# A change to a kernel

A Trainium2 kernel in raw Bass. Each change is traced through the code before it is run; then its result is given, and at the end why.

## The inputs

From the reference program:

~~~python
D_MODEL = 2048
BATCH = 1
SEQ = 256
DEPTH = 2
CHUNK = 64
EPS = 1e-6
M_HEADS = 8
M_DV = D_MODEL // 2 // M_HEADS
M_DK = M_DV // 2
M_CONV = 4
G_HEADS = 4
G_DV = D_MODEL // 2 // G_HEADS
G_DK = G_DV // 2
G_RANK = 16
G_TAU = 16.0
S5_GROUP = 16
S5_GROUPS = D_MODEL // S5_GROUP
S5_STATE = 64
D_FF = ((8 * D_MODEL) // 3 + 127) // 128 * 128
FFN_CONV = 3
M_QK = M_HEADS * M_DK
M_V = M_HEADS * M_DV
G_QK = G_HEADS * G_DK
G_V = G_HEADS * G_DV
SPLITS = (M_QK, M_QK, M_V, M_V, M_HEADS, M_HEADS, G_QK, G_QK, G_V, G_V, G_RANK)
SPLIT_IDX = tuple(np.cumsum(SPLITS)[:-1].tolist())
IN_WIDTH = sum(SPLITS)
MIX_WIDTH = M_V + G_V
N_EVEN = (DEPTH + 1) // 2
N_ODD = DEPTH // 2
kernel_name = "hybrid_mlstm_gla_s5_streaming_encoder"
~~~

The reference program's inputs, by name, type and shape:

~~~text
x: float32 [1, 256, 2048]
norm_mix: float32 [2, 2048]
norm_ffn: float32 [2, 2048]
ffn_w_up: float32 [2, 2048, 11008]
ffn_conv_w: float32 [2, 3, 11008]
ffn_conv_b: float32 [2, 11008]
ffn_w_down: float32 [2, 5504, 2048]
norm_final: float32 [2048]
w_in: float32 [1, 2048, 6176]
m_conv_w: float32 [1, 4, 1024]
m_conv_b: float32 [1, 1024]
m_b_igate: float32 [1, 8]
m_b_fgate: float32 [1, 8]
m_head_norm: float32 [1, 1024]
g_w_gate: float32 [1, 16, 512]
g_b_gate: float32 [1, 512]
g_head_norm: float32 [1, 1024]
w_out: float32 [1, 2048, 2048]
s5_lambda_re: float32 [1, 128, 64]
s5_lambda_im: float32 [1, 128, 64]
s5_log_dt: float32 [1, 128]
s5_b_re: float32 [1, 128, 64, 16]
s5_b_im: float32 [1, 128, 64, 16]
s5_c_re: float32 [1, 128, 16, 64]
s5_c_im: float32 [1, 128, 16, 64]
s5_d: float32 [1, 2048]
s5_w_glu: float32 [1, 2048, 2048]
s5_b_glu: float32 [1, 2048]
~~~

## The kernel

This version passes the check below. Parts that the changes do not touch are left out, as marked.

~~~python
import math
from contextlib import ExitStack, contextmanager
import concourse.bass as bass
from concourse import mybir
P = 128
D = 2048
L = 256
KT = D // P
FF = ((8 * D) // 3 + P - 1) // P * P
FT = FF // P
EPS = 1e-6
M_HEADS, M_DV, M_DK = 8, 128, 64
G_HEADS, G_DV, G_DK, G_RANK, G_TAU = 4, 256, 128, 16, 16.0
HEADS = M_HEADS + G_HEADS
G_ROW = 32
ROWS = G_ROW + HEADS
S5_P, S5_N = 16, 64
S5_G = D // S5_P
PAIRS = S5_G // 2
# ... lines 20 to 30 left out
IN_TILES = 49
B_IN, B_OUT = 0, 2 * IN_TILES
# ... lines 33 to 50 left out
for _name, _n in (("g_mix0", KT), ("g_ffn0", KT), ("g_mix1", KT), ("g_ffn1", KT), ("g_final", KT),
                  ("up0", FT * 8), ("up1", FT * 8), ("mconv", 8 * 5), ("b_i", 1), ("b_f", 1),
                  ("b_g", G_HEADS), ("g_mhead", M_HEADS), ("g_ghead", 2 * G_HEADS), ("s5_d", KT),
                  ("b_glu", KT), ("gqk_scale", 2 * G_HEADS),
# ... lines 55 to 73 left out
def hybrid_encoder(nc, t, out):
    f32, f32r, i32, u32 = mybir.dt.float32, mybir.dt.float32r, mybir.dt.int32, mybir.dt.uint32
    ACT, ALU = mybir.ActivationFunctionType, mybir.AluOpType
    V, A, G, TE = nc.vector, nc.scalar, nc.gpsimd, nc.tensor
    MUL, ADD, SUB, MAX, MIN = ALU.mult, ALU.add, ALU.subtract, ALU.max, ALU.min
    ctx = ExitStack()
    with ctx:
# ... lines 81 to 85 left out
        s5_c = nc.dram_tensor("s5_c", [KT, P, 2 * 4 * T5 * S5_P], f32, kind="Internal").ap()
        s5_t = nc.dram_tensor("s5_t", [KT, P, T5 * S5_P * T5], f32, kind="Internal").ap()
# ... lines 88 to 93 left out
        with ExitStack() as phase:
            def ph(name, shape, dt=f32):
                return phase.enter_context(nc.sbuf_tensor(name, shape, dt))
            bc_in = ph("bc_in", [P, 2, 2, 4, 2, S5_P])
            pt = ph("pt", [P, 2, 4, 2, T5 * S5_P])
            cp = ph("cp", [P, 2, 2, 4, T5 * S5_P])
            bbar = ph("bbar", [P, 2, 4, 2, S5_P])
            k_win = ph("k_win", [P, T5, S5_P, T5])
# ... lines 102 to 106 left out
        ident = sb("ident", [P, P])
# ... lines 108 to 124 left out
        rtmp = sb("rtmp", [P, 2, PAIRS])
        r_step = sb("r_step", [P, PAIRS])
        steps = sb("steps", [P, T5, 2, S5_P, T5])
        skip = sb("skip", [P, KT, S5_P])
        hb_glu = sb("hb_glu", [P, KT])
        with ExitStack() as phase:
            gqk = ph("gqk", [P, 2 * G_HEADS, L])
# ... lines 132 to 135 left out
            decay = ph("decay", [P, G_HEADS, L])
            xk = ph("xk", [P, 2, G_HEADS, L])
            at = ph("at", [P, G_HEADS, 3, P])
            masks = ph("masks", [P, 7, P])
# ... lines 140 to 148 left out
        with ExitStack() as phase:
            p_op = ph("p_op", [P, SLOTS, 4 * 2, S5_N])
            rot = ph("rot", [P, SLOTS, 2, 4, C5])
            t_op = ph("t_op", [P, SLOTS, 4, T5 * S5_P])
            c_op = ph("c_op", [P, SLOTS, 2 * 4, T5 * S5_P])
# ... lines 154 to 161 left out
        ones_l = ones[:, 0:1].broadcast_to([P, L])
        sq = cgv[:, :, :].rearrange("p a b -> p (a b)")
        flat = ut[:, :, :, :].rearrange("p a b t -> p (a b t)")
        rows = flat[0:M_HEADS, 2 * L:].rearrange("p (a t) -> p a t", t=L)
# ... lines 166 to 176 left out
        neg_m, exp_m = sqt[0:HEADS, :], ssq[0:M_HEADS, :]
# ... lines 178 to 199 left out
        hi_done, lo_done, block_used = sem("hi_done"), sem("lo_done"), sem("block_used")
        tile_read = sem("tile_read")
        low_done, conv_new = sem("low_done"), sem("conv_new")
        gate_new, glu_new = sem("gate_new"), sem("glu_new")
        consts_ready, masks_ready = sem("consts_ready"), sem("masks_ready")
# ... lines 205 to 214 left out
        s5_dt_new, s5_cq_new = sem("s5_dt_new"), sem("s5_cq_new")
        s5_b_new, s5_pt_new, s5_bd_new = sem("s5_b_new"), sem("s5_pt_new"), sem("s5_bd_new")
        bc_full = [sem("bc_full0"), sem("bc_full1")]
        s5_dma_p, s5_dma_t = sem("s5_dma_p"), sem("s5_dma_t")
        s5_dma_c = [sem("s5_dma_c0"), sem("s5_dma_c1")]
        rot_new, rot_whole, rot_out = sem("rot_new"), sem("rot_whole"), sem("rot_out")
        z_done, neg2_new, ln_done, lf_new = sem("z_done"), sem("neg2_new"), sem("ln_done"), sem("lf_new")
        rows_new, em_new, a_turned, a_t_new = sem("rows_new"), sem("em_new"), sem("a_turned"), sem("a_t_new")
        v_staged, v_copied = sem("v_staged"), sem("v_copied")
        gla_x, gla_e, gla_qk = sem("gla_x"), sem("gla_e"), sem("gla_qk")
        gla_mm, gla_copied = sem("gla_mm"), sem("gla_copied")
        nm_bc, xe_new, e_new, e_masked = sem("nm_bc"), sem("xe_new"), sem("e_new"), sem("e_masked")
        s_done, st_new, num_done, num_read = sem("s_done"), sem("st_new"), sem("num_done"), sem("num_read")
        rows_done, dd_new, root_rows = sem("rows_done"), sem("dd_new"), sem("root_rows")
        rr_new, rr_bc = sem("rr_new"), sem("rr_bc")
        mix_new, mixh_new, mixl_new = sem("mix_new"), sem("mixh_new"), sem("mixl_new")
        dd_square, gated_new = sem("dd_square"), sem("gated_new")
        us_new, u_out, uk_new = sem("us_new"), sem("u_out"), sem("uk_new")
        u_in = [sem(f"u_in{x}") for x in range(KT // 2)]
        p_full, c_full, t_full, rot_full = ([sem(f"{x}_full{s}") for s in range(SLOTS)] for x in ("p", "c", "t", "rot"))
        x_zero = sem("x_zero")
        x_done, x_read, in_new = sem("x_done"), sem("x_read"), sem("in_new")
        r_new, q_new, xo_new = sem("r_new"), sem("q_new"), sem("xo_new")
        y_done, yg_pair = sem("y_done"), sem("yg_pair")
        ys_in = [sem(f"ys_in{x}") for x in range(len(Y_PARTS))]
        glh_new, gll_new = sem("glh_new"), sem("gll_new")
        def place(b0, n, j):
            return (b0 + j) % RING, (b0 + j) // RING + 1, n // RING
        def act_split(a, b0, n, i, js):
            for j in js:
                s, first, per = place(b0, n, j)
                a.wait_ge(raw_full[s], 16 * first + 16 * per * i)
                if b0 + j >= RING or not isinstance(i, int):
                    a.wait_ge(block_used, b0 + j - RING + 1 + n * i)
                A.activation(hi[:, s, :], raw[:, s, :], ACT.Copy).then_inc(hi_done, 1)
        def dve_split(v, b0, n, i, js):
            for j in js:
                s, _, _ = place(b0, n, j)
                v.wait_ge(hi_done, b0 + j + 1 + n * i)
                V.tensor_tensor(lo[:, s, :], raw[:, s, :], hi[:, s, :].bitcast(f32),
                                SUB).then_inc(lo_done, 1)
        def pe_tile(p, b0, n, i, j0, q, q_i, blocks, x2, ready):
            bank = acc[q % 2]
            if q >= 2:
                p.wait_ge(tile_read, q - 1 + q_i)
            k, total = 0, sum(blocks)
            for m, nk in enumerate(blocks):
                s, _, _ = place(b0, n, j0 + m)
                p.wait_ge(lo_done, b0 + j0 + m + 1 + n * i)
                ready(k + nk)
                for x in range(nk):
                    w = slice(x * P, x * P + P)
                    if k == 0:
                        TE.matmul(bank[:, :], hi[:, s, w], x2[:, k, :, :], start=True, stop=False)
                        last = TE.matmul(bank[:, L:], lo[:, s, w], x2[:, k, 0, :], start=False, stop=False)
                    else:
                        TE.matmul(bank[:, L:], lo[:, s, w], x2[:, k, 0, :], start=False, stop=False)
                        last = TE.matmul(bank[:, :], hi[:, s, w], x2[:, k, :, :], start=False,
                                         stop=k == total - 1)
                    k += 1
                last.then_inc(block_used, 1)
        def low_half(a, q, used, **kw):
            a.wait_ge(block_used, used)
            A.activation(lowt[:, q % 2, :], acc[q % 2][:, L:], ACT.Copy, **kw).then_inc(low_done, 1)
        def joined(v, q, low):
            v.wait_ge(low_done, low)
            return V.tensor_tensor(sumt[:, q % 2, :], acc[q % 2][:, 0:L], lowt[:, q % 2, :], ADD)
        def pool_squares(g, chain, n, q0, new=tile_read):
            g.wait_ge(new, q0 + 1)
            chain(G.tensor_tensor(ssq[:, :], h[:, 0, :], h[:, 0, :], MUL))
            for i in range(1, KT - 1):
                g.wait_ge(new, q0 + 1 + i)
                chain(G.tensor_tensor(sqt[:, :], h[:, i, :], h[:, i, :], MUL))
                ins = G.tensor_tensor(ssq[:, :], ssq[:, :], sqt[:, :], ADD)
                if i < KT - 2:
                    chain(ins)
            ins.then_inc(ssq_ready, 1)
            g.wait_ge(ssq_ready, n - 1)
        def pe_norm(p, n):
            p.wait_ge(ssq_ready, n - 1)
            p.wait_ge(last_square, n - 1 if n < 3 else n - 2)
            for x in range(L // P):
                TE.matmul(pb[5][:, x:x + 1], ssq[:, x * P:(x + 1) * P], ones[:, 0:1], start=True, stop=False)
                last = TE.matmul(pb[5][:, x:x + 1], sqt_root[:, x * P:(x + 1) * P], ones[:, 0:1], start=False, stop=True)
            last.then_inc(norm_sum, 1)
            pe_norm_wide(p, n)
        def pe_norm_wide(p, n):
# ... lines 302 to 313 left out
        def dve_diag(v, chain, n):
            v.wait_ge(norm_root, n)
            chain(V.reciprocal(rstd_t[:, :], root_t[:, :]))
            for x in range(L // P):
                last = V.tensor_scalar(rstd[:, x * P:(x + 1) * P], ident[:, :], rstd_t[:, x:x + 1], None, MUL)
# ... lines 319 to 336 left out
        def dve_low(v, n, g):
            v.wait_ge(xh_new, 8 * (n - 1) + g + 1)
            V.tensor_tensor(xl[:, 2 * g:2 * g + 2, :], ut_pair(g),
                            xh[:, 2 * g:2 * g + 2, :].bitcast(f32), SUB).then_inc(xl_new, 1)
# ... lines 341 to 346 left out
        def _(sp):
# ... lines 348 to 352 left out
            def fetch(b0, n, i, j, src, width):
                s, _, _ = place(b0, n, j)
                if b0 + j >= RING or not isinstance(i, int):
                    sp.wait_ge(lo_done, b0 + j - RING + 1 + n * i)
                sp.dma_start(raw[:, s, 0:width], src).then_inc(raw_full[s], 16)
            def fetch_columns(name, b0, blocks, base=0):
                w = t[name]
                for j in range(4):
                    fetch(b0, 4, 0, j, w[base + j, :, :], BW)
                with sp.Fori(1, blocks // 4) as i:
                    for j in range(4):
                        fetch(b0, 4, i, j, w[base + 4 * i + j, :, :], BW)
            def fetch_down(name, b0, before=None, start=0):
                w = t[name]
                def pair(i):
                    for m in range(2):
                        first = isinstance(i, int) and i == 0 and m == 0
# ... lines 370 to 381 left out
            def load_bc(i, s):
                kt = 2 * i + s
                if isinstance(i, int):
# ... lines 385 to 388 left out
                for part, name in enumerate(("s5_b", "s5_c")):
                    sp.dma_start(bc_in[:, s, part, :, :, :].rearrange("p m a n -> p (m a n)"),
                                 t[name][:, bass.ds(kt * 4 * 2 * S5_P, 4 * 2 * S5_P)]).then_inc(bc_full[s], 16)
            for j in range(2):
                fetch(B_IN, 4, 0, j, t["w_in"][j, :, :], BW)
            fetch_columns("w_in", B_IN + 2, 2 * (IN_TILES - 1), 2)
# ... lines 395 to 432 left out
            for kt in range(SLOTS):
                load_p(kt)
                load_rot(kt)
            freed(3)
            load_u(0)
            load_u(1)
            for kt in range(SLOTS):
                load_t(kt)
                load_c(kt)
                load_u(kt + 2)
            load_u(6)
            load_u(7)
            for kt in range(SLOTS, SLOTS + 3):
                load_p(kt)
            for kt in range(SLOTS, KT):
                if kt + 3 < KT:
                    load_p(kt + 3)
                load_rot(kt)
                load_t(kt)
                load_c(kt)
                if kt in (8, 11):
                    fetch(B_GLU, 4, 0, kt // 3, w[kt // 3, :, :], BW)
            with sp.Fori(1, KT // 2) as i:
                for j in range(4):
                    fetch(B_GLU, 4, i, j, w[4 * i + j, :, :], BW)
            fetch_columns("up1", B_UP1, 4 * FT)
            fetch_down("down1", B_DN1)
            for q in range(4):
                sp.wait_ge(fin_new, q + 1)
                sp.dma_start(out[:, 4 * q:4 * q + 4, :], fin[:, 4 * q:4 * q + 4, :]).then_inc(out_sem, 16)
            sp.wait_ge(out_sem, 64)
        @block.gpsimd
        def _(g):
            chain = Chain(g, pool_chain)
            chain(G.memset(ident[:, :], 0.0))
            chain(G.affine_select(out=ident[:, :], in_=ident[:, :], compare_op=ALU.not_equal, fill=1.0,
                                  base=0, pattern=[[-1, P]], channel_multiplier=1))
            chain(G.memset(strip[:, :], 0.0))
            chain(G.memset(strip[:, HEADS - 1:HEADS], 1.0))
            G.memset(ones[:, :], 1.0).then_inc(consts_ready, 1)
# ... lines 473 to 478 stand in the diff
            G.memset(zv(6)[:, 1, :], 0.0)
            chain(G.tensor_tensor(z(6), lam[:, 0, :], z(5), MUL))
            chain(G.tensor_tensor(z(7), lam[:, 1, :], z(5), MUL))
            G.tensor_scalar(zv(6)[:, 0, :], z(6), -100.0, 80.0, MAX, MIN)
            chain(G.tensor_scalar(z(1), z(7), 1.0 / (2 * math.pi), MAGIC, MUL, ADD))
            chain(G.tensor_scalar(z(1), z(1), MAGIC, None, SUB))
            for part in TWO_PI:
                chain(G.tensor_scalar(z(12), z(1), -part, None, MUL))
                chain(G.tensor_tensor(z(7), z(7), z(12), ADD))
            HALVINGS = 8
            chain(G.tensor_scalar(zv(6), zv(6), 2.0 ** -HALVINGS, None, MUL))
            for v in range(2):
                ins = G.tensor_scalar(zv(7)[:, v, :], z(7), 2.0 ** -HALVINGS, None, MUL)
            chain(ins)
            def cmul(o, x, y, tmp):
                G.tensor_tensor(o[0], x[0], y[0], MUL)
                G.tensor_tensor(tmp[0], x[1], y[1], MUL)
                G.tensor_tensor(o[1], x[0], y[1], MUL)
                chain(G.tensor_tensor(tmp[1], x[1], y[0], MUL))
                G.tensor_tensor(o[0], o[0], tmp[0], SUB)
                chain(G.tensor_tensor(o[1], o[1], tmp[1], ADD))
            zz, ztmp = (zv(6), zv(7)), (zv(12), zv(13))
            q, w = (zv(8), zv(9)), (zv(10), zv(11))
            G.tensor_scalar(zv(8), zv(6), 1.0 / 8, 1.0, MUL, ADD)
            chain(G.tensor_scalar(zv(9), zv(7), 1.0 / 8, None, MUL))
            for k in range(7, 1, -1):
                cmul(w, zz, q, ztmp)
                G.tensor_scalar(zv(8), zv(10), 1.0 / k, 1.0, MUL, ADD)
                chain(G.tensor_scalar(zv(9), zv(11), 1.0 / k, None, MUL))
            cmul(w, zz, q, ztmp)
            cur, nxt = w, q
            for _ in range(HALVINGS):
                G.tensor_scalar(zv(14), cur[0], 2.0, None, ADD)
# ... lines 512 to 517 stand in the diff
            G.memset(powers[:, :, 0, 0], 1.0)
            G.memset(powers[:, :, 0, 1], 0.0)
            G.tensor_scalar(power(1)[0], full[0], 1.0, None, ADD)
            G.tensor_scalar(power(1)[1], full[1], 1.0, None, MUL)
            G.tensor_scalar(rho[:, 1, 0, :], turn[0], 1.0, None, ADD)
            G.tensor_scalar(rho[:, 1, 1, :], turn[1], 1.0, None, MUL)
            chain(G.tensor_scalar(z(18), lam[:, 1, :], -1.0, None, MUL))
            cmul((z(19), z(20)), full, (lam[:, 0, :], z(18)), ztmp)
            G.tensor_tensor(coef[:, 0, :], z(19), z(17), MUL)
            G.tensor_tensor(coef[:, 1, :], z(20), z(17), MUL)
            for k in range(2, T5 + 1):
                cmul(power(k), power(k - 1), power(1), ztmp)
            unit = tuple((rho[:, v, 0, :], rho[:, v, 1, :]) for v in range(2))
            cmul(unit[0], unit[1], unit[1], ztmp)
            cmul(unit[1], unit[0], unit[0], ztmp)
            G.tensor_tensor(z(12), power(T5)[0], unit[1][0], MUL)
# ... lines 534 to 570 stand in the diff
                G.affine_select(out=v, in_=v, compare_op=ALU.is_ge, fill=0.0, base=0,
                                pattern=[[0, 2], [1, P]], channel_multiplier=-1).then_inc(e_masked, 1)
            def turns(n, m0, m1):
                pr = slice(m0, m1)
                w = rot_t[:, :, :].rearrange("p a b -> p (a b)")[:, 0:4 * (m1 - m0) * n].rearrange(
                    "p (x m c) -> p x m c", x=4, c=n)
                gr, gi = (rho[:, 0, part, pr].unsqueeze(2).broadcast_to([P, m1 - m0, n]) for part in range(2))
                c, s = rot_c[:, pr, MID:MID + n], rot_s[:, pr, MID:MID + n]
                G.tensor_tensor(w[:, 0], c, gr, MUL)
                G.tensor_tensor(w[:, 1], s, gi, MUL)
                G.tensor_tensor(w[:, 2], c, gi, MUL)
                chain(G.tensor_tensor(w[:, 3], s, gr, MUL))
                G.tensor_tensor(rot_c[:, pr, MID + n:MID + 2 * n], w[:, 0], w[:, 1], SUB)
                return G.tensor_tensor(rot_s[:, pr, MID + n:MID + 2 * n], w[:, 2], w[:, 3], ADD)
            def next_unit():
                gr, gi = rho[:, 0, 0, :], rho[:, 0, 1, :]
                G.tensor_tensor(rtmp[:, 0, :], gr, gr, MUL)
                G.tensor_tensor(rtmp[:, 1, :], gi, gi, MUL)
                chain(G.tensor_tensor(rho[:, 1, 1, :], gr, gi, MUL))
                G.tensor_tensor(gr, rtmp[:, 0, :], rtmp[:, 1, :], SUB)
                chain(G.tensor_scalar(gi, rho[:, 1, 1, :], 2.0, None, MUL))
            g.wait_ge(mixl_new, 4)
            G.memset(rot_c[:, :, MID], 1.0)
            G.memset(rot_s[:, :, MID], 0.0)
            for part, x in enumerate((rot_c, rot_s)):
                G.tensor_scalar(x[:, :, MID + 1], rho[:, 1, part, :], 1.0, None, MUL)
                ins = G.tensor_scalar(rho[:, 0, part, :], rho[:, 1, part, :], 1.0, None, MUL)
            chain(ins)
            for n in (2, 4, 8):
                next_unit()
                chain(turns(n, 0, PAIRS))
            for i in range(KT - 1):
                g.wait_ge(tile_read, Q_OUT + 1 + i)
                chain(G.tensor_tensor(sqt[:, :], h[:, i, :], h[:, i, :], MUL))
                if i == 0:
                    chain(G.tensor_scalar(ssq[:, :], sqt[:, :], 1.0, None, MUL))
                else:
                    ins = G.tensor_tensor(ssq[:, :], ssq[:, :], sqt[:, :], ADD)
                    if i < KT - 2:
                        chain(ins)
# ... lines 611 to 628 left out
            def input_powers(kt):
# ... lines 630 to 636 left out
                fr, fi = (coef[:, part, pairs].unsqueeze(2).broadcast_to([P, 4, S5_P]) for part in range(2))
# ... lines 638 to 640 left out
                G.tensor_tensor(bbar[:, s, :, 0, :], bb[:, 0], bb[:, 1], SUB)
                G.tensor_tensor(bbar[:, s, :, 1, :], bb[:, 2], bb[:, 3], ADD).then_inc(s5_b_new, 1)
                g.wait_ge(s5_b_new, kt + 1)
                for part in range(2):
                    for d in range(2):
                        ins = G.tensor_tensor(
                            pq_pt[:, d], bbar[:, s, :, d, :].unsqueeze(3).broadcast_to([P, 4, S5_P, T5]),
                            pow_in[:, pairs, :, (part + d) % 2].unsqueeze(2).broadcast_to([P, 4, S5_P, T5]), MUL)
                    chain(ins)
                    o = pt[:, s, :, part, :].rearrange("p m (c r) -> p m c r", c=S5_P)
                    ins = G.tensor_tensor(o, pq_pt[:, 0], pq_pt[:, 1], ADD if part else SUB)
# ... lines 652 to 674 left out
            for kt in range(KT):
# ... lines 676 to 679 left out
                for a in range(2):
                    ins = G.tensor_tensor(xo[o][:, 2 * a:2 * a + 2, :, 1:], qq[:, o, :, :, 0:C5 - 1],
                                          rot[:, s, a, :, 0:C5 - 1].unsqueeze(1).broadcast_to([P, 2, 4, C5 - 1]), MUL)
                chain(ins)
                G.tensor_tensor(xo[o][:, 0, :, 1:], xo[o][:, 0, :, 1:], xo[o][:, 3, :, 1:], SUB).then_inc(xo_new, 1)
# ... lines 685 to 687 left out
        def _(a):
# ... lines 689 to 692 left out
            act_split(a, B_IN, 4, 0, range(LEAD))
# ... lines 694 to 696 left out
            act_split(a, B_IN, 4, 0, range(LEAD, 2 * LEAD))
            act_split(a, B_IN + 4, 4, 0, range(2))
            low_half(a, 1, B_IN + 4, scale=col("gqk_scale", 0))
            act_split(a, B_IN + 4, 4, 0, range(2, 4))
            a.wait_ge(neg2_new, 1)
            A.activation(xk[:, 0, :, :], xk[:, 0, :, :], ACT.Exp)
            chain(A.activation(rows[:, 2, :], rows[:, 2, :], ACT.Exp))
            A.activation(xk[:, 0, :, :], xk[:, 0, :, :], ACT.Ln, bias=col("one"))
            A.activation(rows[:, 2, :], rows[:, 2, :], ACT.Ln, bias=col("one", n=M_HEADS)).then_inc(ln_done, 1)
            low_half(a, 2, B_IN + 6, scale=col("gqk_scale", 1))
            with a.Fori(1, 4) as i:
                for m in range(2):
                    act_split(a, B_IN + 4, 4, i, range(2 * m, 2 * m + 2))
                    low_half(a, 1 + m, B_IN + 4 + 2 * m + 4 * i,
# ... lines 711 to 714 left out
            def conv_tile(i, m):
                act_split(a, B_IN + 20, 4, i, range(2 * m, 2 * m + 2))
                if m == 1:
                    tanh_of_conv(i, 0)
                elif not isinstance(i, int):
                    tanh_of_conv(i - 1, 1)
                low_half(a, 9 + m, B_IN + 20 + 2 * m + 4 * i)
            conv_tile(0, 0)
            conv_tile(0, 1)
            with a.Fori(1, 4) as i:
                conv_tile(i, 0)
                conv_tile(i, 1)
            tanh_of_conv(3, 1)
            a.wait_ge(rows_new, 1)
            A.activation(exp_m, rows[:, 4, :], ACT.Exp, scale=-2.0).then_inc(em_new, 1)
            for i in range(8):
                act_split(a, B_IN + 36, 4, i, range(2))
                a.wait_ge(gla_x, i + 1)
                A.activation(xk[:, i % 2, :, :], xk[:, i % 2, :, :], ACT.Exp,
                             scale=1.0 / G_TAU).then_inc(gla_e, 1)
                act_split(a, B_IN + 36, 4, i, range(2, 4))
                if i % 2 == 1:
                    g = i // 2
                    a.wait_ge(block_used, B_IN + 34 + V_BLOCKS * (g + 1))
# ... lines 739 to 753 left out
            for k in range(16):
                b = B_IN + 68 + 2 * k
# ... lines 756 to 857 left out
            def store_u(i):
                a.wait_ge(us_new, 2 * i + 2)
                if not (isinstance(i, int) and i == 0):
# ... lines 861 to 863 left out
            def diagonal(i, s):
                kt = 2 * i + s
                a.wait_ge(s5_b_new, kt + 1)
                if not isinstance(i, int):
                    a.wait_ge(s5_kt_turned, kt - 1)
                for two in range(2):
                    r = slice(S5_N * two, S5_N * (two + 1))
                    ins = A.activation(bd[r, s, :, :, S5_P * two:S5_P * (two + 1)], bbar[r, s, :, :, :], ACT.Copy)
                ins.then_inc(s5_bd_new, 1)
            def store_p_t(i, s):
                kt = 2 * i + s
                a.wait_ge(s5_kt_turned, kt + 1)
                if not (isinstance(i, int) and kt == 0):
# ... lines 877 to 880 left out
                k = pb[2][:, 0:S5_P * T5].rearrange("p (c r) -> p c r", r=T5)
# ... lines 882 to 891 left out
            def down_and_store(i, m):
                act_split(a, B_DN0 + LEAD, 12, i, range(6 * m, 6 * m + 2))
                first = isinstance(i, int)
# ... lines 895 to 907 left out
            def steps_of(kt):
                if kt >= 2:
                    a.wait_ge(q_new, kt - 1)
                A.activation(rdat[:, kt % 2, :, 1:], r_step[:, 4 * kt:4 * kt + 4].unsqueeze(2).broadcast_to(
# ... lines 912 to 917 left out
            def move_y(x):
                k0, k1 = Y_PARTS[x]
                a.wait_ge(yg_pair, k1 // 2)
                for m in range(4):
                    a.dma_start(ych[2 * S5_P * m:2 * S5_P * (m + 1), k0 // 4, :, k0 % 4:k0 % 4 + k1 - k0, :]
# ... lines 923 to 967 left out
        def _(v):
# ... lines 969 to 971 left out
            chain(V.tensor_scalar(z(0), lam[:, 2, :], -87.3, 88.0, MAX, MIN))
            chain(V.tensor_scalar(z(1), z(0), 1.0 / math.log(2.0), MAGIC, MUL, ADD))
            chain(V.tensor_scalar(z(1), z(1), MAGIC, None, SUB))
# ... lines 975 to 981 left out
            chain(V.tensor_tensor(x_sq[:, 0], x_sq[:, 0], x_sq[:, 1], ADD))
            for q in (2, 3):
                v.wait_ge(sq_new, q + 1)
                chain(V.tensor_tensor(x_sq[:, 0], x_sq[:, 0], x_sq[:, q], ADD))
            chain(V.tensor_tensor(x_sq[:, 0, 0:2], x_sq[:, 0, 0:2], x_sq[:, 0, 2:4], ADD))
            V.tensor_tensor(ssq[:, :], x_sq[:, 0, 0, :], x_sq[:, 0, 1, :], ADD).then_inc(first_sum, 1)
            dve_split(v, B_IN, 4, 0, range(1))
            v.wait_ge(params_in, 16)
            dve_diag(v, chain, 1)
            chain(V.tensor_scalar(z(3).bitcast(i32), z(1), 127.0, None, ADD))
            chain(V.tensor_scalar(z(4).bitcast(i32), z(3).bitcast(i32), 23, None, ALU.logical_shift_left))
            chain(V.tensor_tensor(z(5), z(2), z(4), MUL))
            chain(V.tensor_tensor(z(16), lam[:, 0, :], lam[:, 0, :], MUL))
            chain(V.tensor_tensor(z(21), lam[:, 1, :], lam[:, 1, :], MUL))
            chain(V.tensor_tensor(z(16), z(16), z(21), ADD))
            V.reciprocal(z(17), z(16)).then_inc(s5_dt_new, 1)
            dve_spread(v, 1)
            dve_scaled(v, 1, "g_mix0", lambda: dve_split(v, B_IN, 4, 0, range(1, LEAD)))
            dve_split(v, B_IN, 4, 0, range(LEAD, 2 * LEAD))
            v.wait_ge(block_used, 2)
            V.tensor_scalar(rows[:, 0, :], acc[0][0:8, 0:L], col("b_i", n=8), None, ADD)
            V.tensor_scalar(rows[:, 1, :], acc[0][32:40, 0:L], col("b_f", n=8), None, ADD)
            V.tensor_scalar(glr, acc[0][64:80, 0:L], 1.0, None, MUL).then_inc(tile_read, 1)
            dve_split(v, B_IN + 4, 4, 0, range(2))
            def gqk_tile(i, m):
                v.wait_ge(low_done, 1 + m + 2 * i)
                V.scalar_tensor_tensor(gqk[:, bass.ds(2 * i + m, 1), :].squeeze(1), acc[(1 + m) % 2][:, 0:L],
                                       par[:, bass.ds(COLS["gqk_scale"] + 2 * i + m, 1)],
                                       lowt[:, (1 + m) % 2, :], MUL, ADD).then_inc(tile_read, 1)
            gqk_tile(0, 0)
            v.wait_ge(z_done, 1)
            for x in range(G_HEADS):
                ins = V.tensor_scalar(xk[:, 1, x, :], pb[x // 2][:, (x % 2) * L:(x % 2) * L + L],
                                      col("b_g", x), None, ADD)
            chain(ins)
            chain(V.scalar_tensor_tensor(xk[:, 0, :, :], xk[:, 1, :, :], -1.0, xk[:, 1, :, :], MUL, MIN))
            V.scalar_tensor_tensor(rows[:, 2, :], rows[:, 1, :], -1.0, rows[:, 1, :], MUL, MIN).then_inc(neg2_new, 1)
            dve_split(v, B_IN + 4, 4, 0, range(2, 4))
            gqk_tile(0, 1)
            with v.Fori(1, 4) as i:
# ... lines 1022 to 1039 stand in the diff
                x = sumt[:, q % 2, :]
                chain(V.tensor_scalar(o[:, :], x, par[:, bass.ds(base + taps - 1, 1)],
                                      par[:, bass.ds(base + taps, 1)], MUL, ADD))
                for d in range(1, taps):
                    ins = V.scalar_tensor_tensor(o[:, d:L], x[:, 0:L - d],
                                                 par[:, bass.ds(base + taps - 1 - d, 1)], o[:, d:L],
                                                 MUL, ADD)
                    if d < taps - 1:
                        chain(ins)
                ins.then_inc(conv_new, 1)
            def silu(i, m):
# ... lines 1051 to 1065 stand in the diff
            silu(3, 1)
            def value_half(g):
                v.wait_ge(block_used, B_IN + 34 + V_BLOCKS * (g + 1))
                banks = pb[4:6] if g % 2 == 0 else acc
                V.tensor_scalar(vals[:, 0, 4 * P * g:4 * P * (g + 1)], banks[0][:, :], 1.0, None,
                                MUL).then_inc(v_staged, 1)
            V.memset(at[:, :, :, :], 0.0)
            def gla_scale(m):
                s, n = m % 2, P >> m
                v.wait_ge(gla_e, m + 1)
                xv = xk[:, s, :, :].rearrange("p h (j a w) -> p (h j) a w", a=2, w=n)
                qv = gqk[:, 0:4, :].rearrange("p h (j a w) -> p (h j) a w", a=2, w=n)
                kv = gqk[:, 4:8, :].rearrange("p h (j a w) -> p (h j) a w", a=2, w=n)
                V.tensor_tensor(xv[:, :, 0, :], xv[:, :, 0, :], kv[:, :, 0, :], MUL)
                V.tensor_tensor(xv[:, :, 1, :], xv[:, :, 1, :], qv[:, :, 1, :], MUL).then_inc(gla_qk, 1)
            def gla_copy(m):
                v.wait_ge(gla_mm, m + 1)
                s = m % 2
                if m == 0:
                    V.tensor_scalar(at[:, :, 1, :], pb[0][:, :].rearrange("p (h t) -> p h t", h=4), 1.0,
                                    None, MUL).then_inc(gla_copied, 1)
                    return
                if m == 1:
                    v.wait_ge(masks_ready, 1)
                v.wait_ge(gla_copied, m)
                mask = (masks[:, m - 1, :] if m < 8 else ident[:, :]).bitcast(u32)
                for x in range(2):
                    ins = V.copy_predicated(at[:, 2 * x:2 * x + 2, 0::2, :],
                                            mask.unsqueeze(1).unsqueeze(1).broadcast_to([P, 2, 2, P]),
                                            pb[2 * s + x][:, :].rearrange("p (h a t) -> p h a t", h=2, a=2))
                ins.then_inc(gla_copied, 1)
            for i in range(8):
                dve_split(v, B_IN + 36, 4, i, range(2))
                if i == 0:
                    v.wait_ge(a_turned, 1)
                    V.tensor_scalar(a_t[:, :, :], pb[3][:, 0:2 * M_HEADS].rearrange("p (a b) -> p a b", a=2),
                                    1.0, None, MUL).then_inc(a_t_new, 1)
                gla_scale(i)
                dve_split(v, B_IN + 36, 4, i, range(2, 4))
                if i >= 2:
# ... lines 1106 to 1108 left out
            def exponents(m):
                s = m % 2
                v.wait_ge(nm_bc, m + 1)
                V.tensor_scalar(xe[:, s, 0:2, :].rearrange("p a t -> p (a t)"), pb[s][:, 0:L],
                                a_t[:, 0, m:m + 1], 0.0, ADD, MIN)
                V.tensor_scalar(xe[:, s, 2, :], pb[s][:, P:L], a_t[:, 1, m:m + 1], 0.0, ADD,
                                MIN).then_inc(xe_new, 1)
# ... lines 1116 to 1130 left out
            def mixed(x):
# ... lines 1132 to 1135 left out
                else:
                    r = pb[5 if x < 6 else 2][:, x % 2 * L:x % 2 * L + L].unsqueeze(1).broadcast_to([P, 2, L])
                V.scalar_tensor_tensor(nt[:, 2 * x:2 * x + 2, :], nt[:, 2 * x:2 * x + 2, :], 0.5, r,
                                       MUL, MUL).then_inc(mix_new, 1)
            def mix_low(q):
                v.wait_ge(mixh_new, q + 1)
                V.tensor_tensor(xl[:, 4 * q:4 * q + 4, :], nt[:, 4 * q:4 * q + 4, :],
                                xh[:, 4 * q:4 * q + 4, :].bitcast(f32), SUB).then_inc(mixl_new, 1)
            for k in range(16):
                dve_split(v, B_IN + 68 + 2 * k, 4, 0, range(2))
# ... lines 1146 to 1155 left out
                if k == 13:
                    v.wait_ge(dd_square, 1)
                    v.wait_ge(em_new, 1)
                    chain(V.scalar_tensor_tensor(dd, exp_m, 1e30, dd, MIN, MAX))
# ... lines 1160 to 1186 left out
            dve_split(v, B_OUT + LEAD, 4, 0, range(1))
# ... lines 1188 to 1191 left out
            dve_split(v, B_OUT + LEAD, 4, 0, range(1, 2))
# ... lines 1193 to 1198 left out
            dve_split(v, B_OUT + LEAD, 4, 0, range(2, 4))
            residual_tile(0, 1, Q_OUT, B_OUT + 4)
            with chain.loop(1, KT // 2, 2) as i:
                for m in range(2):
                    dve_split(v, B_OUT + LEAD, 4, i, range(2 * m, 2 * m + 2))
                    residual_tile(i, m, Q_OUT, B_OUT + 2 * m + 2 + 4 * i)
            def ffn(b_up, b_dn, q_up, q_dn, n, layer, gain):
                dve_last_square(v, *((tile_read, Q_OUT + KT) if layer == 0 else (glu_new, KT)))
                dve_split(v, b_up + LEAD, 4, 0, range(0, 1))
                dve_norm(v, chain, n)
                dve_scaled(v, 2 + layer, gain, lambda: dve_split(v, b_up + LEAD, 4, 0, range(1, 2)))
# ... lines 1210 to 1214 left out
                def low(i):
                    v.wait_ge(ah_new, layer * FT + 1 + i)
                    V.tensor_tensor(al[:, bass.ds(i, 1), :], th[:, 1:2, :],
                                    ah[:, bass.ds(i, 1), :].bitcast(f32), SUB).then_inc(al_new, 1)
                def up_pair(i, first):
                    if not first:
                        dve_split(v, b_up + LEAD, 4, i, range(0, 2))
# ... lines 1222 to 1224 left out
                    dve_split(v, b_up + LEAD, 4, i, range(2, 4))
# ... lines 1226 to 1239 left out
                else:
                    def down(i, js):
                        for m in range(2):
                            dve_split(v, b_dn + LEAD, 12, i, js[m])
# ... lines 1244 to 1247 left out
            def output_products(i, s, part):
                kt = 2 * i + s
                cr, ci = bc_in[:, s, 1, :, 0, :], bc_in[:, s, 1, :, 1, :]
                for d, (x, y) in enumerate(((cr, 2 * part), (ci, 1 - part))):
                    last = V.tensor_tensor(
                        pq_cp[:, d], x.unsqueeze(3).broadcast_to([P, 4, S5_P, T5]),
                        powers[:, bass.ds(4 * kt, 4), 0:T5, y].unsqueeze(2).broadcast_to([P, 4, S5_P, T5]), MUL)
                last.then_inc(s5_cq_new, 1)
            def output_sum(i, s, part):
                o = cp[:, s, part, :, :].rearrange("p m (c r) -> p m c r", c=S5_P)
                return V.tensor_tensor(o, pq_cp[:, 0], pq_cp[:, 1], SUB)
            def down_and_form(i, s):
                kt = 2 * i + s
                first = isinstance(i, int)
                dve_split(v, B_DN0 + LEAD, 12, i, range(6 * s, 6 * s + 1))
# ... lines 1263 to 1267 left out
                dve_split(v, B_DN0 + LEAD, 12, i, range(6 * s + 1, 6 * s + 2))
                v.wait_ge(s5_cq_new, 3 * kt + 1)
                output_sum(i, s, 0).then_inc(s5_cq_new, 1)
                dve_split(v, B_DN0 + LEAD, 12, i, range(6 * s + 2, 6 * s + 3))
                v.wait_ge(s5_cq_new, 3 * kt + 2)
                output_products(i, s, 1)
                dve_split(v, B_DN0 + LEAD, 12, i, range(6 * s + 3, 6 * s + 4))
                v.wait_ge(s5_cq_new, 3 * kt + 3)
                output_sum(i, s, 1).then_inc(s5_kt_new, 1)
                dve_split(v, B_DN0 + LEAD, 12, i, range(6 * s + 4, 6 * s + 6))
# ... lines 1278 to 1284 left out
            def scaled(q, k0, k1):
# ... lines 1286 to 1288 left out
                V.tensor_tensor(x, x, rr5.unsqueeze(1).unsqueeze(1).broadcast_to([P, 4, k1 - k0, C5]),
                                MUL).then_inc(uk_new, 1)
            def rotate_in(kt):
# ... lines 1292 to 1297 left out
                for a, to in enumerate((by_cos[o], by_sin[o])):
                    ins = V.tensor_tensor(to, x, rot[:, s, a, :, :].unsqueeze(1).broadcast_to([P, 2, 4, C5]), MUL)
                ins.then_inc(x_read, 1)
            def turned(kt):
# ... lines 1302 to 1304 left out
                V.tensor_tensor(by_sin[o][:, 0], by_cos[o][:, 1], by_sin[o][:, 0], SUB).then_inc(in_new, 1)
# ... lines 1306 to 1316 left out
            def gelu_low(x):
                k0, k1 = Y_PARTS[x]
                v.wait_ge(glh_new, x + 1)
                V.tensor_tensor(tiles(xl, k0, k1), ych[:, k0 // 4, :, k0 % 4:k0 % 4 + k1 - k0, :],
                                tiles(xh, k0, k1).bitcast(f32), SUB).then_inc(gll_new, 1)
# ... lines 1322 to 1345 left out
            dve_split(v, B_GLU + LEAD, 8, 0, range(0, 2))
# ... lines 1347 to 1349 left out
            for m in range(1, 4):
                dve_split(v, B_GLU + LEAD, 8, 0, range(2 * m, 2 * m + 2))
                gated(0, m)
            with chain.loop(1, KT // 4, 4) as i:
                for m in range(4):
                    dve_split(v, B_GLU + LEAD, 8, i, range(2 * m, 2 * m + 2))
# ... lines 1356 to 1364 left out
        def _(p):
# ... lines 1366 to 1388 left out
            pe_tile(p, B_IN + 2, 4, 0, 0, 1, 0, two, xx, always)
            p.wait_ge(gate_in, 16)
            p.wait_ge(tile_read, 1)
            for x in range(G_HEADS):
# ... lines 1393 to 1395 left out
            pe_tile(p, B_IN + 2, 4, 0, 2, 2, 0, two, xx, always)
            pairs_of_tiles(B_IN + 2, 1, 8, xx, always, start=1)
            def value_blocks(g, js):
# ... lines 1399 to 1405 left out
                for j in js:
                    b = B_IN + 34 + V_BLOCKS * g + j
# ... lines 1408 to 1418 left out
            p.wait_ge(rows_new, 1)
            for half in range(2):
                last = TE.transpose(pb[3][:, half * M_HEADS:(half + 1) * M_HEADS],
                                    rows[:, 3, half * P:(half + 1) * P], ident[0:M_HEADS, 0:M_HEADS])
            last.then_inc(a_turned, 1)
            def gla_level(m):
# ... lines 1425 to 1431 left out
                for x in range(G_HEADS):
                    if m == 0:
                        last = TE.matmul(pb[0][:, x * P:(x + 1) * P], xk[:, 0, x, 0:P], xk[:, 0, x, P:L],
                                         start=True, stop=True)
                        continue
                    for c in range(2):
                        w = slice(c * P, (c + 1) * P)
                        lhs, rhs = (xk[:, s, x, w], xk[:, s, x, w]) if m < 8 else (gqk[:, 4 + x, w], gqk[:, x, w])
                        last = TE.matmul(pb[2 * s + x // 2][:, (x % 2 * 2 + c) * P:(x % 2 * 2 + c + 1) * P],
                                         lhs, rhs, start=True, stop=True)
                last.then_inc(gla_mm, 1)
# ... lines 1443 to 1447 left out
            def scores(m):
# ... lines 1449 to 1454 left out
                TE.matmul(pb[s][:, 0:L], ident[0:HEADS, m:m + 1].broadcast_to([HEADS, P]), neg_m,
# ... lines 1456 to 1497 left out
            for k in range(16):
                pe_tile(p, B_IN + 66 + 2 * k, 4, 0, 0, 17 + k, 0, two, xx,
# ... lines 1500 to 1520 left out
            for x in range(4):
                bank = pb[(0, 1, 3, 4)[x]]
                for e in range(2):
                    m = 2 * x + e
                    last = TE.matmul(bank[:, e * L:(e + 1) * L], ident[0:M_HEADS, m:m + 1].broadcast_to([M_HEADS, P]),
                                     rr[0:M_HEADS, :], start=True, stop=True)
                last.then_inc(rr_bc, 1)
            for m in range(G_HEADS):
                last = TE.matmul(pb[5 if m < 2 else 2][:, m % 2 * L:m % 2 * L + L],
                                 ident[G_ROW:ROWS, G_ROW + m:G_ROW + m + 1].broadcast_to([HEADS, P]),
# ... lines 1531 to 1602 left out
            def kt_turn(i, s, wait):
# ... lines 1604 to 1609 left out
                for m in range(4):
                    for part in range(2):
                        TE.matmul(pb[2][32 * m:32 * m + 32, 0:T5 * S5_P], bd[:, s, m, part, :],
                                  cp[:, s, part, m, :], start=part == 0, stop=False, skip_group_check=True)
                TE.matmul(pb[2][:, 0:S5_P * T5].rearrange("p (c r) -> p c r", r=T5)[:, :, 0], ident[:, :],
                          skip[:, bass.ds(kt, 1), :].squeeze(1), start=False, stop=True, skip_group_check=True)
                for m in range(4):
                    last = TE.transpose(pb[0][:, m * P:(m + 1) * P], pt[:, s, m, :, :].rearrange("p a n -> p (a n)"),
                                        ident[:, :])
# ... lines 1619 to 1702 left out
def lay_out(inp):
# ... lines 1704 to 1740 left out
    par[:, COLS["gqk_scale"]:COLS["gqk_scale"] + G_HEADS] = G_DK ** -0.5
    par[:, COLS["gqk_scale"] + G_HEADS:COLS["gqk_scale"] + 2 * G_HEADS] = 1.0
# ... lines 1743 to 1772 left out
~~~

## The check

Each version is built for the chip and then run in the instruction-level simulator with its race detector on. The run must end, and the outputs must be finite and agree with the reference within bounds. A version can fail by a data race, a semaphore race, a deadlock, NaN or inf, wrong values, a read of memory that it has not written, or a refusal by the build. The simulator fills memory that was never written with NaN and refuses most reads of bytes that still belong to an earlier tile.

## Change 1, to the kernel above

~~~diff
--- before.py
+++ after.py
@@ -473,6 +473,21 @@
             chain(G.memset(steps[:, :, :, :, :], 0.0))
             for j in range(T5):
                 G.memset(steps[:, j, :, :, j], 1.0)
+            chain(G.memset(masks[:, :, :], 0.0))
+            n = P // 2
+            for m in range(7):
+                v = masks[:, m, :].rearrange("p (j w) -> p j w", w=2 * n)
+                chain(G.memset(v[:, :, n:], 1.0))
+                chain(G.affine_select(out=v, in_=v, compare_op=ALU.is_ge, fill=0.0, base=0,
+                                      pattern=[[-2 * n, P // (2 * n)], [0, 2 * n]], channel_multiplier=1))
+                ins = G.affine_select(out=v, in_=v, compare_op=ALU.is_ge, fill=0.0, base=n - 1,
+                                      pattern=[[2 * n, P // (2 * n)], [0, 2 * n]], channel_multiplier=-1)
+                chain(ins) if m < 6 else ins.then_inc(masks_ready, 1)
+                n //= 2
+            chain(G.memset(rtmp[:, 0, 0:S5_P], 0.0))
+            for x in range(P // S5_P):
+                chain(G.tensor_tensor(rtmp[:, 0, 0:S5_P], rtmp[:, 0, 0:S5_P],
+                                      ident[:, S5_P * x:S5_P * (x + 1)], ADD))
             TWO_PI = (6.28125, 1.9350051879882812e-3, 3.0199157663e-7)
             g.wait_ge(s5_in, 16)
             g.wait_ge(s5_dt_new, 1)
@@ -512,6 +527,18 @@
                 chain(G.tensor_scalar(zv(15), cur[1], 1.0, None, MUL))
                 cmul(nxt, cur, (zv(14), zv(15)), ztmp)
                 cur, nxt = nxt, cur
+            def gla_exponents(m):
+                s, n = m % 2, P >> m
+                if m >= 2:
+                    g.wait_ge(gla_mm, m - 1)
+                v = xk[:, s, :, :].rearrange("p h (j a w) -> p (h j) a w", a=2, w=n)
+                b = decay[:, :, :].rearrange("p h (j a w) -> p (h j) a w", a=2, w=n)
+                mid = b[:, :, 0, n - 1:n].broadcast_to([P, G_HEADS * L // (2 * n), n])
+                G.tensor_tensor(v[:, :, 0, :], mid, b[:, :, 0, :], SUB)
+                G.tensor_tensor(v[:, :, 1, :], b[:, :, 1, :], mid, SUB).then_inc(gla_x, 1)
+            g.wait_ge(lf_new, 1)
+            gla_exponents(0)
+            gla_exponents(1)
             ztmp = (z(12), z(13))
             full, turn = tuple(x[:, 0, :] for x in cur), tuple(x[:, 1, :] for x in cur)
             power = lambda k: (powers[:, :, k, 0], powers[:, :, k, 1])
@@ -534,37 +561,12 @@
             chain(G.tensor_tensor(z(13), power(T5)[1], unit[1][1], MUL))
             G.tensor_tensor(r_step[:, :], z(12), z(13), ADD)
             chain(G.tensor_scalar(powers[:, :, :, 2], powers[:, :, :, 1], -1.0, None, MUL))
-            chain(G.memset(masks[:, :, :], 0.0))
-            n = P // 2
-            for m in range(7):
-                v = masks[:, m, :].rearrange("p (j w) -> p j w", w=2 * n)
-                chain(G.memset(v[:, :, n:], 1.0))
-                chain(G.affine_select(out=v, in_=v, compare_op=ALU.is_ge, fill=0.0, base=0,
-                                      pattern=[[-2 * n, P // (2 * n)], [0, 2 * n]], channel_multiplier=1))
-                ins = G.affine_select(out=v, in_=v, compare_op=ALU.is_ge, fill=0.0, base=n - 1,
-                                      pattern=[[2 * n, P // (2 * n)], [0, 2 * n]], channel_multiplier=-1)
-                chain(ins) if m < 6 else ins.then_inc(masks_ready, 1)
-                n //= 2
-            chain(G.memset(rtmp[:, 0, 0:S5_P], 0.0))
-            for x in range(P // S5_P):
-                chain(G.tensor_tensor(rtmp[:, 0, 0:S5_P], rtmp[:, 0, 0:S5_P],
-                                      ident[:, S5_P * x:S5_P * (x + 1)], ADD))
             g.wait_ge(params_in, 16)
             chain(G.tensor_tensor(skip[:, :, :], rtmp[:, 0, 0:S5_P].unsqueeze(1).broadcast_to([P, KT, S5_P]),
                                   par[:, COLS["s5_d"]:COLS["s5_d"] + KT].unsqueeze(2).broadcast_to([P, KT, S5_P]),
                                   MUL))
-            g.wait_ge(lf_new, 1)
-            n = P
-            for m in range(8):
-                s = m % 2
-                if m >= 2:
-                    g.wait_ge(gla_mm, m - 1)
-                v = xk[:, s, :, :].rearrange("p h (j a w) -> p (h j) a w", a=2, w=n)
-                b = decay[:, :, :].rearrange("p h (j a w) -> p (h j) a w", a=2, w=n)
-                mid = b[:, :, 0, n - 1:n].broadcast_to([P, G_HEADS * L // (2 * n), n])
-                G.tensor_tensor(v[:, :, 0, :], mid, b[:, :, 0, :], SUB)
-                G.tensor_tensor(v[:, :, 1, :], b[:, :, 1, :], mid, SUB).then_inc(gla_x, 1)
-                n //= 2
+            for m in range(2, 8):
+                gla_exponents(m)
             for m in range(M_HEADS):
                 g.wait_ge(e_new, m + 1)
                 v = xe[:, m % 2, 0::2, :]
@@ -1022,18 +1024,6 @@
                 for m in range(2):
                     dve_split(v, B_IN + 4, 4, i, range(2 * m, 2 * m + 2))
                     gqk_tile(i, m)
-            V.memset(neg_m, 0.0)
-            v.wait_ge(ln_done, 1)
-            V.scalar_tensor_tensor(rows[:, 3, :], rows[:, 1, :], 0.0, rows[:, 2, :], MIN, SUB)
-            chain(V.scalar_tensor_tensor(xk[:, 0, :, :], xk[:, 1, :, :], 0.0, xk[:, 0, :, :], MIN, SUB))
-            for x in range(G_HEADS):
-                ins = V.tensor_tensor_scan(decay[:, x, :], ones_l[:, :], xk[:, 0, x, :], 0.0, MUL, ADD)
-            ins.then_inc(lf_new, 1)
-            chain(V.tensor_tensor_scan(rows[:, 2, :], ones_l[0:M_HEADS, :], rows[:, 3, :], 0.0, MUL, ADD))
-            chain(V.tensor_tensor(rows[:, 3, :], rows[:, 0, :], rows[:, 2, :], SUB))
-            chain(V.tensor_tensor_scan(rows[:, 5, :], rows[:, 3, :], rows[:, 3, :], 0.0, MAX, MAX))
-            V.tensor_scalar(neg_m[0:M_HEADS], rows[:, 5, :], -1.0, None, MUL)
-            V.tensor_tensor(rows[:, 4, :], rows[:, 2, :], rows[:, 5, :], ADD).then_inc(rows_new, 1)
             def conv(q, low, used, o, base, taps):
                 joined(v, q, low).then_inc(tile_read, 1)
                 v.wait_ge(tile_read, used)
@@ -1051,15 +1041,31 @@
                 v.wait_ge(tanh_done, 1 + m + 2 * i)
                 chain(V.scalar_tensor_tensor(mqk[:, bass.ds(2 * i + m, 1), :], th[:, m:m + 1, :], 1.0,
                                              cgv[:, 0:1, :], ADD, MUL))
-            def conv_tile(i, m):
-                dve_split(v, B_IN + 20, 4, i, range(2 * m, 2 * m + 2))
+            def conv_tile(i, m, split=True):
+                if split:
+                    dve_split(v, B_IN + 20, 4, i, range(2 * m, 2 * m + 2))
                 if m == 1:
                     silu(i, 0)
                 elif not isinstance(i, int):
                     silu(i - 1, 1)
                 conv(9 + m, 9 + m + 2 * i, 10 + m + 2 * i, cg, COLS["mconv"] + 5 * (2 * i + m), 4)
-            conv_tile(0, 0)
-            conv_tile(0, 1)
+            dve_split(v, B_IN + 20, 4, 0, range(2))
+            V.memset(neg_m, 0.0)
+            v.wait_ge(ln_done, 1)
+            V.scalar_tensor_tensor(rows[:, 3, :], rows[:, 1, :], 0.0, rows[:, 2, :], MIN, SUB)
+            chain(V.scalar_tensor_tensor(xk[:, 0, :, :], xk[:, 1, :, :], 0.0, xk[:, 0, :, :], MIN, SUB))
+            for x in range(G_HEADS):
+                ins = V.tensor_tensor_scan(decay[:, x, :], ones_l[:, :], xk[:, 0, x, :], 0.0, MUL, ADD)
+            ins.then_inc(lf_new, 1)
+            dve_split(v, B_IN + 20, 4, 0, range(2, 3))
+            conv_tile(0, 0, False)
+            dve_split(v, B_IN + 20, 4, 0, range(3, 4))
+            chain(V.tensor_tensor_scan(rows[:, 2, :], ones_l[0:M_HEADS, :], rows[:, 3, :], 0.0, MUL, ADD))
+            chain(V.tensor_tensor(rows[:, 3, :], rows[:, 0, :], rows[:, 2, :], SUB))
+            chain(V.tensor_tensor_scan(rows[:, 5, :], rows[:, 3, :], rows[:, 3, :], 0.0, MAX, MAX))
+            V.tensor_scalar(neg_m[0:M_HEADS], rows[:, 5, :], -1.0, None, MUL)
+            V.tensor_tensor(rows[:, 4, :], rows[:, 2, :], rows[:, 5, :], ADD).then_inc(rows_new, 1)
+            conv_tile(0, 1, False)
             with chain.loop(1, 4, 2 * 4) as i:
                 conv_tile(i, 0)
                 conv_tile(i, 1)
~~~

### Trace

1. Hunks in order.
 - Pool, after `steps`: the `masks` build (with `masks_ready`) and the `rtmp[:, 0, 0:S5_P]` sum of `ident` blocks now come before the `s5_in` and `s5_dt_new` waits.
 - Pool, after the `HALVINGS` loop: new `gla_exponents(m)`, a wait on `lf_new`, and calls for m = 0 and 1 on `xk`, `decay` and `gla_x`.
 - Pool, before `skip`: the old mask and `rtmp` builds go. The old eight-trip loop becomes calls for m = 2 to 7 after `skip`.
 - DVE, after the gqk loop: the block producing `neg_m`, `rows`, `decay`, `lf_new` and `rows_new` goes.
 - DVE, conv stage: `conv_tile` gets `split=True`. The first two tiles are written out with the removed block cut in two between their splits. `lo_done`, `lf_new`, `rows_new`, `tile_read` and `conv_new` are touched.

2. Are the masks still the same data? The first trip has n = 64, v of shape [P, 1, 128], and the memset of `v[:, :, 64:]`. A middle trip m = 3 has n = 8. The last trip m = 6 has n = 1 and v of [P, 64, 2], with `masks_ready` on its last select. Each step is chained except the last, whose reader is DVE through `v.wait_ge(masks_ready, 1)`. The text is identical to the removed block. `ident`, read by the `rtmp` adds, was chained on the same queue before `consts_ready`.

3. Does `rtmp[:, 0, 0:S5_P]` survive until `skip` reads it? The printed code between the two points writes `zv`/`z` slots, `powers`, `rho`, `coef`, `r_step` and `xk`. `next_unit` writes `rtmp` only after `g.wait_ge(mixl_new, 4)`, past `skip`. `rtmp` is its own `sb` tensor. All eight adds are chained, so the value is complete.

4. Does the early write to `masks` hit live bytes? `masks` is its own tensor in the GLA phase. The buffers `pt`, `cp` and `k_win` of the sibling phase may share its bytes, but their use for S5 comes after GLA in every engine's order. The views `z`, `zv` and `x_sq` are defined on lines left out. If one of them lay over `masks`, the old place after their last Pool use would have been safe and the new one not. The printed text does not show such an overlap, so this remains a risk and not a finding.

5. Does `gla_exponents` give the old indices? Old n went 128, 64, ..., 1 for m = 0..7. `P >> m` gives the same: m = 0 gives 128, m = 3 gives 16, m = 7 gives 1. For m = 0 the view is (h j) = 4, a = 2, w = 128, and `mid` broadcasts 4 × 256 / 256 = 4 rows by 128, which matches. `n`, `v`, `b`, `mid` and `s` are local to the function, so the outer `q, w` and `cur` pairs stay intact. No later printed Pool line reads an `n` left by the removed loops; `turns` takes its own.

6. Is `xk` free when Pool writes m = 0 and 1? DVE reads `xk[:, 1]` and writes `xk[:, 0]` in a chained instruction, then four scans read `xk[:, 0]` and the fourth carries `lf_new`. The DVE queue is strict FIFO, and the increment fires on completion of the last scan. Pool waits for it. For m = 2, `g.wait_ge(gla_mm, 1)` protects slot 0 as before. The two Pool writes of one level are disjoint, and each core takes its own partitions in order, so the `gla_x` increment on the second, which joins all cores, covers the first.

7. Can unchained `gla_exponents` ops harm the S5 arithmetic around them? The last `cmul` ends in a chained add. The two levels read `decay` and write `xk` only. The following reads of `full`, `turn` and z(17) touch other names. The old code let DVE write `xk` and `decay` while Pool used the z slots, with no wait ordering them until `lf_new`. An overlap there would already have raced, so it is excluded by the printed waits.

8. Does Pool's earlier `lf_new` wait close a cycle? `lf_new` needs `ln_done`, which ACT posts after `neg2_new` and before its gqk loop. It also needs DVE's splits of blocks B_IN+20 and +21. Those need ACT's `act_split` in `conv_tile(0, 0)`, whose predecessors include `low_half` for tiles 2 to 8. Pool supplies only constants to that path. Pool's signals that come later, such as `e_masked` or `s5_b_new`, have consumers later than `lf_new`. No cycle passes through Pool.

9. DVE against ACT in the new conv order. DVE splits 20 and 21 (`lo_done` B_IN+22), forms `decay`, then splits 22, waiting for `hi_done` B_IN+23. ACT reaches that after `low_half(a, 9, B_IN+20)`, which needs `block_used` B_IN+20. PE's tile 9 uses blocks B_IN+18 and +19, split in gqk trip i = 3. It also needs `tile_read` 8, and gqk tiles 1 to 8 plus the gate tile have brought it to 9. ACT then splits 22 and 23 back to back, before `tanh_of_conv(0, 0)`. So DVE's split of 23 needs nothing DVE still owes.

10. Ring values: RING is on lines left out. ACT's wait for block 23 is B_IN+24−RING. Blocks through 21 can be consumed only once tile 9 is read (PE's tile 10 waits `tile_read` 9, already met by tiles 0 to 8). SP's `lo_done` wait for block 23 is the same number, and 22 blocks are split by then. Any RING of 4 or more is met; `fetch` uses four blocks per trip with `n // RING` in `place`, and the passing order needed similar lead.

11. Conv counts. `conv_tile(0, 0, False)` has i an int, so no silu; `conv(9, 9, 10, ...)` waits `low_done` 9 and raises `tile_read` to 10, which it then waits for. `conv_tile(0, 1, False)` runs `silu(0, 0)` needing `tanh_done` 1, which ACT gives after `conv_new` 1, already posted. Then it waits `low_done` 10, fed by blocks 20 and 21. The loop's splits begin at i = 1, so blocks 20 to 23 are each split once and in order, and `lo_done` keeps its meaning. `chain.loop(1, 4, 2 * 4)` still has 3 conv chains plus 1 silu chain per tile.

12. Same-engine reads in the cut block. `rows[:, 3]` is written unchained, but the next, chained `xk` operation waits for its own completion, later in the FIFO. The scan into `rows[:, 2]` comes long after. The steps to `rows[:, 5]` are chained. The last two instructions only read it, and `rows_new` sits on the later one. The Trainium skill page on VectorE warns that DRAIN does not protect a read after write; here the chain does.

13. Lifetimes lengthened: `rows` 0 now lives across `conv(9)`, and ACT's first tanh can run while `rows` 0 and 2 are in use. Rows 3 and 4 already lived across every conv tile, so conv's own tensors avoid those. `rows` starts at flat offset 2L; whether `cg` or `th` touches row 0 to 2 bytes rests on left-out lines. The `neg_m` memset of `sqt` only moves later, still ahead of `rows_new`, and PE reads it after that wait.

14. Weighing: counts, waits and arithmetic agree with the old ones, and no new operand kind appears. The riskiest new access is Pool's `xk` write inside the S5 arithmetic, closed by `g.wait_ge(lf_new, 1)`. What remains is a possible hidden alias of `masks` or of `rows` 0 to 2. The forecast is that the version passes.

Verdict before the run: it passes the check (chance of passing: 79 in 100).

### Result

The version failed with a data race.

~~~text
PsumBankConflict: PSUM bank conflict (core 0): PE WRITE(bank1) and the earlier DVE READ(bank1) both use PSUM bank 1, partitions 0-31, and nothing orders them: the earlier instruction is DVE instruction #107 and engine PE is only synchronized with DVE instructions through #106.
Prior Instruction I-3762 : DVE TensorTensor wait:S[low_done]>=9 out=[dt.float32@sumt_set+256:[[512, 128], [1, 256]]] in=[dt.float32@bank1_set:[[512, 128], [1, 256]], dt.float32@lowt_set+256:[[512, 128], [1, 256]]] op=AluOpType.add  update:S[tile_read]++1
Current Instruction I-5798 :  PE Matmult wait:S[lo_done]>=R[PE_tmp_5795] out=[dt.float32@bank1_set:[[512, 128], [1, 512]]] in=[dt.float32r@xx_set:[[8192, 128], [1, 512]], dt.float32r@hi_set+2048:[[4096, 128], [1, 128]]] start_tensor_calc=True stop_tensor_calc=False tile_size=(128, 128) tile_position=(0, 0) 
~~~

## Trying a fix

The earlier access, DVE #107, is the read of bank 1 in `joined` for `conv(9, ...)`: it waits `low_done` 9 and raises `tile_read` to 10. The current access is PE's first matmul into that bank for, likely, tile 11, from blocks B_IN+22 and +23. The message shows PE ordered only through #106, so no `tile_read` 10 wait covers it. In `pe_tile` that wait stands under `if q >= 2`; the left-out loop likely passes q = 1 with a register `q_i`, so odd tiles skip it. Their order came from `lo_done`: `conv(9)` preceded the split of block 22. The line `dve_split(v, B_IN + 20, 4, 0, range(2, 3))` now raises `lo_done` to B_IN+23 first. A repair must put that split after `conv(9)`; doing it there rests on no left-out call. The split of block 23 already follows.

~~~diff
--- before.py
+++ after.py
@@ -1058,7 +1058,6 @@
                 ins = V.tensor_tensor_scan(decay[:, x, :], ones_l[:, :], xk[:, 0, x, :], 0.0, MUL, ADD)
             ins.then_inc(lf_new, 1)
-            dve_split(v, B_IN + 20, 4, 0, range(2, 3))
             conv_tile(0, 0, False)
-            dve_split(v, B_IN + 20, 4, 0, range(3, 4))
+            dve_split(v, B_IN + 20, 4, 0, range(2, 4))
             chain(V.tensor_tensor_scan(rows[:, 2, :], ones_l[0:M_HEADS, :], rows[:, 3, :], 0.0, MUL, ADD))
             chain(V.tensor_tensor(rows[:, 3, :], rows[:, 0, :], rows[:, 2, :], SUB))
~~~

With the read of tile 9 ahead of the split of block 22 in DVE's queue, `lo_done` B_IN+23 again comes after that read. `conv(9)` needs only blocks B_IN+18 and +19, so no cycle appears, and every count keeps its value. Later odd tiles keep the loop's old order. The remaining risk is a hidden overlap of `rows` 0 to 2 with buffers of `conv` or `silu`, or a later fault; a pass is likely. Chance of passing: 86 in 100.

The patched version passed the check.

The pass confirms that the new order cures the race; the patched version was not run on a chip. That a loop passes q = 1 remains the try's guess at left-out lines. "A repair must put that split after `conv(9)`" is too strong: a wait for the read in `pe_tile`, at `if q >= 2:`, is another place. Given up is only the split of block 22 ahead of `conv(9)`.

## Why change 1 failed

The rule comes from the message and the Trainium skill's PSUM page: two engines on one bank and quadrant must be ordered. Before the change DVE's program order supplied that, since the increment for block 22 came after tile 9's read. By that page a chip is harmed too: an overlap raises `PSUM_COLLISION` with wrong data, and a `start=True` write before the read destroys tile 9 (not run).

The trace in hindsight. Step 9 likely went wrong first. It says of tile 9 "It also needs `tile_read` 8", but `if q >= 2:` gives a tile called with q = 1 no such wait, in any trip. It assumed that every tile guards its bank.

Step 10 then treated the early split of block 22 as a ring question, and its only bank guard was "PE's tile 10 waits `tile_read` 9". That covers tiles 0 to 8, not tile 9's read, which makes the count 10. So its sentence that blocks through 21 "can be consumed only once tile 9 is read" is false: tile 10 uses bank 0 and needs only `tile_read` 9. Step 11 checked that blocks 20 to 23 are split once and in order, and so concluded that "`lo_done` keeps its meaning". Its second meaning, that the previous tile in the same bank had been read, was lost.

Following block 22 forward would have raised the question: it opens tile 11, `acc[q % 2]` is bank 1, and `conv(9 + m, ...)` now stands after that split.

Step 14 carried the error on: it said that "counts, waits and arithmetic agree with the old ones" and left only a hidden alias as a risk, although the order of an increment and a read had changed.

To carry over. When a change moves a signal ahead of a PSUM access on the engine that posts it, find the next access by another engine to that bank and quadrant. Check that some wait, its own or an earlier one in its queue, still orders it after the moved-past access, in its looped form as well as its unrolled one.
